# A change to a kernel

A Trainium2 kernel in raw Bass. Each change is traced through the code before it is run; then its result is given, and at the end why.

## The inputs

From the reference program:

~~~python
D_MODEL = 1024
BATCH = 1
SEQ = 256
DEPTH = 2
EPS = 1e-6
NEG_INF = -1e30
HEAD_DIM = 64
ATT_HEADS = 8
ATT_WIDTH = ATT_HEADS * HEAD_DIM
MOBA_BLOCK = 256
MOBA_TOPK = 3
MOBA_Q_CHUNK = 32
ROPE_THETA = 10000.0
CONV_WIDTH = 256
CONV_GROUPS = 4
CONV_KERNEL = 31
GLA_HEADS = 4
GLA_DK = 64
GLA_DV = 64
GLA_KWIDTH = GLA_HEADS * GLA_DK
GLA_VWIDTH = GLA_HEADS * GLA_DV
GLA_GATE_RANK = 16
GLA_TAU = 16.0
GLA_CHUNK = 64
MIX_WIDTH = ATT_WIDTH + CONV_WIDTH + GLA_VWIDTH
IN_WIDTH = 3 * ATT_WIDTH + 2 * CONV_WIDTH + 2 * GLA_KWIDTH + 2 * GLA_VWIDTH + GLA_GATE_RANK
D_FF = 2816
FFN_RES = 0.5
N_MOD = 9
DEPTH_2 = 4
N_MIXERS = 3
MEM_LEN = 256
DA_HEADS = 8
DA_QK_DIM = 64
DA_V_DIM = 2 * DA_QK_DIM
Q_BLOCK = 128
REL_BUCKETS = 32
REL_MAX_DIST = 128
HG_EXPAND = 128
HG_HEADS = D_MODEL // HG_EXPAND
HG_V_DIM = D_MODEL // HG_HEADS
HG_CHUNK = 64
SG_CHUNK = 128
SG_GROUPS = 8
SG_WIDTH = D_MODEL
SG_GROUP_DIM = SG_WIDTH // SG_GROUPS
CA_HEADS = 4
CA_HEAD_DIM = D_MODEL // CA_HEADS
def setup_inputs(seed=0):
    out = dict(first_inputs(seed))
    for name, value in second_inputs(seed + 1).items():
        if name != "x":
            out[name + "_2"] = value
    return out
def setup_inputs(seed=0):
    import zlib
    import numpy as np
    out = dict(_drawn_inputs(seed))
    spreads = {}
    factors = {'ffn1_norm': 2.807,
     'q_norm': 8.0,
     'k_norm': 8.0,
     'conv_b': 2.83,
     'conv_norm_g': 2.887,
     'conv_norm_b': 5.801,
     'gla_gate_b': 5.476,
     'gla_out_norm': 5.093,
     'ffn2_norm': 3.195,
     'norm_cross_2': 8.0,
     'norm_mem_2': 8.0,
     'norm_final_2': 2.819,
     'da_lk1_2': 3.573,
     'da_lk2_2': 6.297,
     'da_subln_2': 3.188,
     'hg_lower_bounds_2': 5.121,
     'hg_onorm_2': 6.033,
     'sg_vnorm_2': 8.0}
    for name, (base, spread) in spreads.items():
        noise = np.random.default_rng([zlib.crc32(name.encode()), seed]).standard_normal(out[name].shape)
        drawn = base * np.exp(spread * noise) if base else spread * noise
        out[name] = __import__('jax').numpy.asarray(drawn.astype(out[name].dtype))
    for name, factor in factors.items():
        out[name] = (out[name] * factor).astype(out[name].dtype)
    return out
~~~

## The kernel

This version passes the check below. Parts that the changes do not touch are left out, as marked.

~~~python
from contextlib import ExitStack
import numpy as np
import concourse.bass as bass
from concourse import mybir
F32 = mybir.dt.float32
F32R = mybir.dt.float32r
I32 = mybir.dt.int32
ALU = mybir.AluOpType
ACT = mybir.ActivationFunctionType
AX = mybir.AxisListType
P = 128
D = 1024
KT = D // P
S = 256
ST = S // P
DEPTH1 = 2
DEPTH2 = 4
DFF = 2816
STEPS = DFF // 256
HD = 64
EPS = 1e-6
NEG = -1e30
SLOTS = 4
UNIT = 2048
AHEAD = SLOTS - 1
N_MOD = 9
ADA_UNITS = N_MOD * D // 256
ADA_BUFS = 4
# ... lines 29 to 35 stand in the diff
                  ("level", 7 * 128), ("tril", 128), ("freq", 1), ("eps", 1), ("one", 1), ("bucket", 384)):
    CONST[_name] = (_at, _n)
    _at += _n
N_CONST = _at
N_RESIDENT = CONST["bucket"][0]
def shape_constants():
    c = np.zeros((P, N_CONST), np.float32)
    def put(name, a):
        at, n = CONST[name]
        c[:a.shape[0], at:at + n] = a
    i = np.arange(P)
    put("ident", np.eye(P))
    put("ones", np.ones((P, P)))
    put("block", (i[:, None] // HD == i[None, :] // HD).astype(np.float32))
    rope = np.zeros((P, P))
    for m in range(P):
        if m % HD < HD // 2:
            rope[m + HD // 2, m] = -1.0
        else:
            rope[m - HD // 2, m] = 1.0
    put("rope", rope)
    diagonal = np.where(i[None, :] <= i[:, None], 0.0, NEG)
    put("causal", np.concatenate([diagonal, np.zeros((P, P)), diagonal], 1))
    levels = []
    for n in range(7):
        m = 1 << n
        s, t = i[:, None], i[None, :]
        levels.append((s // (2 * m) == t // (2 * m)) & (s % (2 * m) < m) & (t % (2 * m) >= m))
    put("level", np.concatenate(levels, 1).astype(np.float32))
    put("tril", (i[None, :] <= i[:, None]).astype(np.float32))
    one_hot = np.zeros((BUCKETS + 1, 384), np.float32)
# ... lines 67 to 79 left out
    put("one", np.ones((P, 1)))
# ... lines 81 to 83 left out
    at = 0
# ... lines 85 to 95 left out
class Stage:
    def __init__(self, kind, i=None, gain=None, ready=None, bank=None, mod=None, source=None, free=None,
                 pos=None, reads=None, modnorm=None, units=None, src=None, name=None, l=None, mixer=None,
# ... lines 99 to 102 left out
        self.mod, self.source, self.free, self.pos = mod, source, free, pos
# ... lines 104 to 108 left out
class Unit:
    def __init__(self, pos, slot, use, read, what, cols=256, token_major=False, bank=True):
        self.pos, self.slot, self.use, self.read, self.bank = pos, slot, use, read, bank
        self.what, self.cols, self.token_major = what, cols, token_major
class Plan:
# ... lines 114 to 127 left out
    def columns(self, w, c0, n, what, token_major=False, cols=256, bank=True):
        view = w.rearrange("(k p) m -> p k m", p=P)
        return [self.unit(view[:, :, c0 + 256 * i:c0 + 256 * i + cols], KT * cols, (what, i), cols, token_major, bank)
                for i in range(n)]
    def ffn(self, w_in, w_out):
        self.slot = 0
        a_view = w_in.rearrange("(k p) m -> p k m", p=P)
        st = Stage(kind="ffn", uses=list(self.uses), reads=list(self.reads), pos=len(self.stream))
# ... lines 136 to 145 left out
        for j in range(1, STEPS):
# ... lines 147 to 149 left out
        out(STEPS - 1)
        self.slot = 0
        return st
def build(nc, a, out):
    ctx = ExitStack()
    with ctx:
        def sb(name, shape, dt=F32):
            return ctx.enter_context(nc.sbuf_tensor(name, shape, dt))
        def sem(name):
            return ctx.enter_context(nc.semaphore(name))
        raw = sb("raw", [P, SLOTS, UNIT])
        whi = sb("whi", [P, SLOTS, UNIT], F32R)
        wlo = sb("wlo", [P, SLOTS, UNIT], F32R)
        x = sb("x", [P, KT, S])
        hhi = sb("hhi", [P, KT, S], F32R)
        hlo = sb("hlo", [P, KT, S], F32R)
        mhi = sb("mhi", [P, KT, S], F32R)
        mlo = sb("mlo", [P, KT, S], F32R)
        ghi = sb("ghi", [P, 2, S], F32R)
        glo = sb("glo", [P, 2, S], F32R)
        con = sb("con", [P, N_RESIDENT])
        vec = sb("vec", [P, 4, P])
        mods = sb("mods", [P, 2 * N_MOD * KT])
        gain = sb("gain", [P, KT])
        scale_out = sb("scale_out", [P, KT])
        silu_c = sb("silu_c", [P, KT])
        taps = sb("taps", [P, DEPTH1, 2, CONV_K])
        rstd = sb("rstd", [P, 2, S])
        cs = sb("cs", [P, 2, S])
        gate_w = sb("gate_w", [P, DEPTH1, S])
        lower = sb("lower", [P, 2, KT])
        lam = sb("lam", [P, 16])
        stat = sb("stat", [P, 2, 16])
        W = sb("work", [P, 12288])
        ps = ctx.enter_context(nc.psum_tensor("ps", [P, 8, 512], F32))
        scratch = nc.dram_tensor("bias_rows", (P, 8, 384), F32, kind="Internal").ap()
        def const(name, rows=P):
            at, n = CONST[name]
            return con[0:rows, at:at + n]
        ident, ones, block = const("ident"), const("ones"), const("block")
        eps = const("eps")
        def col(name, i=0, n=1):
            tile, at = ROWS[name]
            return vec[:, tile, at + i:at + i + n]
        def work(at, *dims):
            n = int(np.prod(dims))
            v = W[:, at:at + n]
            if len(dims) == 2:
                return v.rearrange("p (a b) -> p a b", a=dims[0])
            if len(dims) == 3:
                return v.rearrange("p (a b c) -> p a b c", a=dims[0], b=dims[1])
            return v
        norm_x = work(0, KT, S)
        silu_a, product = work(2048, 2, S), work(2560, 2, S)
        tok = work(2048, ST, D)
        ada_acc, ada_raw = work(3584, 2, 256), work(4096, ADA_BUFS, KT, 256)
        rows = raw[:, 3, 0:512].rearrange("p (t c) -> p t c", t=4)
        conv_rows = raw[:, 3, 512:1024].rearrange("p (l c) -> p l c", l=DEPTH1)
        bucket = raw[:, 3, 1024:1408]
        pos_i = raw[:, 3, 1408:1664].bitcast(I32)
        bias_rows, bias_cols = raw[:, 3, 1664:1696], raw[:, 3, 1696:1704]
        bias_vec = raw[:, 3, 1664:2048]
        angle, turns, turned_sin, turned_cos = (raw[:, 2, 256 * n:256 * (n + 1)] for n in range(4))
        bias_line = raw[:, 2, 1024:1408]
        lb = raw[:, 2, 1408:1536].rearrange("p (n c) -> p n c", n=16)
        lam_in = raw[:, 2, 1536:2048].rearrange("p (n c) -> p n c", n=4)
        mq, mk, mv = work(0, 4, S), work(1024, 4, S), work(2048, ST, 512)
        m_s, m_pt = work(3072, 2, 384), work(3840, 2, 384)
        conv_h, conv_acc = work(3072, 2, S + CONV_K - 1), work(3072 + 2 * (S + CONV_K - 1), 2, S)
        m_sq, m_rs = work(4608, 512), work(5120, 512)
        m_t, m_rope = work(5632, 2, 512), work(6656, 512)
        c_q, c_k, c_f = work(7168, 2, S), work(7680, 2, S), work(8192, 2, S)
        c_v, c_r = work(8704, ST, S), work(9216, 2, S)
        c_A = work(9728, 4, 3 * P)
        gate_min, gate_abs, conv_sq = work(9728, 2, S), work(10240, 2, S), work(10752, 512)
        conv_y = work(11264, 2, S)
        c_g, conv_sig = conv_sq[:, 0:256], conv_y
        dq, dk, dv = work(0, KT, S), work(2048, KT, S), work(4096, ST, D)
        d_bias, d_s, d_pt = work(6144, 8, S), work(8192, 2, 2, 384), work(9728, 2, 384)
        d_sq, d_rs = work(10496, 512), work(11008, 512)
        hq, hk, hf, hv = work(0, KT, S), work(2048, KT, S), work(4096, KT, S), work(6144, ST, D)
        h_A = work(8192, 8, 3 * P)
        h_sq, h_rs, h_gate = work(4096, 512), work(4608, 512), work(2048, KT, S)
        su, sv = work(0, KT, S), work(2048, ST, D)
        s_wT, s_bias, s_w, s_t = work(4096, 8, P), work(5120, 8, P), work(6144, 8, P), work(7168, 2, 512)
        s_junk = work(8192, D)
        xk, xv, xq = work(2048, KT, S), work(4096, ST, D), work(6144, KT, S)
        x_p, x_pt = work(8192, 2, 512), work(9216, 2, 512)
        landed = [sem(f"unit_landed{i}") for i in range(SLOTS)]
# ... lines 239 to 242 left out
        q = {n: sem(n) for n in (
            "const_in mem_in token_in rows_in misc_in bias_out aux_in "
            "rows_turned misc_turned bias_mm vec_copied tok_turned tok_copied pro_v pro_s c_ready "
            "ada_sum ada_red ada_col "
# ... lines 247 to 253 left out
        ada_landed = [sem(f"ada_landed{i}") for i in range(ADA_BUFS)]
# ... lines 255 to 259 left out
        PRO = Lane("pro_v", "vec cols line pos ang sin_a sin_b sin_c sin_d sin_e sin_f sin cos_a cos_b cos_c "
# ... lines 261 to 271 left out
        def norm(name, i, ready, bank, mod=None, source=None):
            st = Stage(kind="norm", i=take("norm"), gain=(name, KT * i), ready=ready, bank=bank, mod=mod,
                       source=source, free=last_use[0], pos=len(plan.stream), reads=list(plan.reads),
# ... lines 275 to 341 left out
            ready = out_project(w_out)
            wkv = a["ca_w_kv_2"][i]
            kunits = project("cross", plan.columns(wkv, 0, 4, "xk"), src="mem")
            norm("norm_cross_2", i, ready, 4)
            vunits = project("cross", plan.columns(wkv, D, 4, "xv", token_major=True), src="mem")
            qunits = project("cross", plan.columns(a["ca_w_q_2"][i], 0, 4, "xq"))
            stages.append(Stage(kind="cross", units=kunits + vunits + qunits, last=qunits[-1], heads=take("heads", 4),
                                pairs=take("pairs", 4)))
            ready = out_project(a["ca_w_o_2"][i])
            norm("norm_ffn_2", i, ready, 4)
            ready = ffn(a["ffn_w_gu_2"][i], a["ffn_w_down_2"][i])
        norm("norm_final_2", 0, ready, 2, source="final")
        stages.append(Stage(kind="final"))
        current = None
        for st in stages:
            if st.kind == "norm" and st.source is None:
                current = st.i
            st.h = current
        n_norms = sum(st.kind == "norm" for st in stages)
        n_stream = len(plan.stream)
        def all_read(units):
            need = {}
            for u in units:
                if u.bank:
                    need[u.slot] = u.read + 1
            return [(read[s], n) for s, n in need.items()]
        def bank_read(u):
            return read[u.slot], u.read + 1
        def product_of(u):
            return used[u.slot], u.use + 1
        def split_ahead(split):
            at = [0]
            last = {}
            def ahead(pos):
                while at[0] < n_stream and at[0] <= pos + AHEAD:
                    s, use, _, size = plan.stream[at[0]]
                    if last.get(s, -1) >= max(pos, 0):
                        return
                    split(s, use, size)
                    last[s] = at[0]
                    at[0] += 1
            return ahead
        def tiles4(v, cols, keep=slice(None)):
            return v.rearrange("p (c t) -> p c t", t=cols)[:, keep, :]
        def ffn_pos(st, j):
            base = st.pos + 2 + 4 * (j - 1)
            return (st.pos, st.pos + 1, None, None) if j == 0 else (base, base + 1, base + 2, base + 3)
        def Lane_conv_s(l, k):
            return q["conv_s"], 4 * l + k
        def tree_base(n):
            return n
        SG_V = SG_T = 4
        MIX_F = (0, 20)
        def mixer_done(st):
            m = st.mixer
            if m.kind == "mix1":
                return [(q["conv_lo"], m.l + 1), (q["values_lo"], m.pairs + 4),
                        (q["tree_lo"], tree_base(m.tree) + 1)]
            if m.kind == "hgrn_out":
                return [(q["tree_lo"], tree_base(m.tree) + 4)]
            if m.kind == "sgu":
                return [(q["sgu_lo"], 4)]
            return [(q["values_lo"], m.pairs + 4)]
        def rows2(v):
            return v.rearrange("p (a b) -> p a b", a=2)
        def level_parts(v, m):
            return v.rearrange("p k (b h m) -> p (k b) h m", h=2, m=m)
        UPS = 1 + 3 * 7 - 1
        block_ = ctx.enter_context(nc.Block())
        @block_.sync
        def _(sp):
# ... lines 413 to 415 left out
            def stream(upto):
                while sent[0] < min(upto, n_stream):
# ... lines 418 to 429 left out
                    else:
                        load(landed[s], dst.rearrange("p (k m) -> p k m", k=KT), src)
                    sent[0] += 1
            def ada(u):
                l, w = divmod(u, ADA_UNITS)
                if u >= ADA_BUFS:
                    sp.wait_ge(q["ada_sum"], 8 * (2 * ((u - ADA_BUFS) // 2) + 2))
                view = a["ada_w"][l].rearrange("(k p) m -> p k m", p=P)
                load(ada_landed[u % ADA_BUFS], ada_raw[:, u % ADA_BUFS], view[:, :, 256 * w:256 * (w + 1)])
# ... lines 439 to 443 left out
            for st in stages:
                if st.kind == "prologue":
# ... lines 446 to 467 left out
                    for u in range(ADA_BUFS):
# ... lines 469 to 471 left out
                    for u in range(ADA_BUFS, 8):
# ... lines 473 to 477 left out
                elif st.kind == "ffn":
                    stream(st.pos + 2)
                    if st.ada:
                        u, per = st.ada
                        stream(st.pos + 2 + 4)
                        if st.i:
                            sp.wait_ge(q["norm_lo"], 8 * (st.h + 1))
                        for j in range(STEPS - 1):
                            stream(st.pos + 2 + 4 * min(j + 1, STEPS - 1))
                            for n in range(per[j]):
                                ada(u + n)
                            u += per[j]
                    stream(st.pos + 2 + 4 * (STEPS - 1) + 2)
                elif st.kind in ("project", "mix1", "out"):
                    if st.kind == "project" and st.name == "diff":
                        d = next(t for t in stages if t.kind == "diff" and t.units is st.units)
                        sp.wait_ge(q["ffn_lo"], STEPS * (3 + d.layer) + 1)
# ... lines 495 to 498 left out
                    if st.kind == "project" and st.name == "sgu":
                        sp.wait_ge(q["ffn_lo"], STEPS * 5 + 1)
                        load(q["aux_in"], s_w, a["sg_w_s_2"][0].rearrange("g t s -> t g s"))
                        load(q["aux_in"], s_bias, a["sg_b_s_2"][0].partition_broadcast(P))
                    stream(st.units[-1].pos + 1)
# ... lines 504 to 510 left out
        def _(pool):
            nc.gpsimd.memset(gate_w[96:128, :, :], 0.0).then_inc(q["pro_s"], 1)
            for s, use, _, size in plan.stream:
                if s in LO_ON_DVE:
# ... lines 515 to 521 left out
        def _(act):
# ... lines 523 to 528 left out
            ahead = split_ahead(round_hi)
            def prologue(st):
# ... lines 531 to 534 left out
                f(silu_c[:, :], col("c", 0, KT), ACT.Silu).then_inc(q["c_ready"], 1)
# ... lines 536 to 543 left out
            def start(st):
# ... lines 545 to 549 left out
                ahead(-1)
            def norm(st):
                i = st.i
                if i:
                    ahead(st.pos)
# ... lines 555 to 568 left out
                for k in range(KT):
# ... lines 570 to 576 left out
            def ffn(st):
                for j in range(STEPS):
                    pa, pb, o0, o1 = ffn_pos(st, j)
                    ahead(pa)
# ... lines 581 to 584 left out
                    ahead(pb)
                    if j:
                        ahead(o1)
# ... lines 588 to 591 left out
                ahead(ffn_pos(st, STEPS)[3] - 2)
# ... lines 593 to 605 left out
            def take_out(u):
                ahead(u.pos)
# ... lines 608 to 634 left out
            def mix1(st):
                us = st.units
                GA = 4 * st.l
                for n, u in enumerate(us):
# ... lines 639 to 657 left out
                    if 7 <= n <= 10:
                        ahead(us[n + 1].pos)
# ... lines 660 to 772 left out
            def outp(st):
                for u in st.units:
                    ahead(u.pos)
# ... lines 776 to 787 left out
        def _(dve):
            v = nc.vector
            stt, tt, ts = v.scalar_tensor_tensor, v.tensor_tensor, v.tensor_scalar
            def take_lo(s, use, size):
                if s not in LO_ON_DVE:
# ... lines 793 to 798 left out
            ahead = split_ahead(take_lo)
# ... lines 800 to 802 left out
            def prologue(st):
# ... lines 804 to 814 left out
                pro("pos", v.tensor_copy(angle, pos_i))
# ... lines 816 to 824 left out
                    pro(name + "_c", ts(turns, turns, magic, None, ALU.subtract))
                    pro(name + "_d", stt(dst, turns, -t1, angle, ALU.mult, ALU.add))
                    pro(name + "_e", stt(dst, turns, -t2, dst, ALU.mult, ALU.add))
                    pro(name + "_f", stt(dst, turns, -t3, dst, ALU.mult, ALU.add))
                    if shift:
                        pro(name + "_g", ts(dst, dst, turn / 4, None, ALU.add))
                    pro(name, ts(dst, dst, 3.1415925, -3.1415925, ALU.min, ALU.max))
                tt(lam_in[:, 0, :], lam_in[:, 0, :], lam_in[:, 1, :], ALU.mult)
                pro("lam_m", tt(lam_in[:, 2, :], lam_in[:, 2, :], lam_in[:, 3, :], ALU.mult))
                v.tensor_reduce(lam[:, 4:6], rows2(lam_in[:, 0, :]), AX.X, ALU.add)
                pro("lam_s", v.tensor_reduce(lam[:, 6:8], rows2(lam_in[:, 2, :]), AX.X, ALU.add))
                dve.wait_ge(q["c_ready"], 4)
                pro("lam_d", tt(lam[:, 0:2], lam[:, 10:12], lam[:, 8:10], ALU.subtract))
                for j in range(2):
                    m = ts(lam[:, j:j + 1], lam[:, j:j + 1], -LAM_INIT[j], None, ALU.add)
                pro("lam", m)
                for j in range(2):
                    ts(lam[:, 12 + j:13 + j], col("da_subln_2", j), 1.0 - LAM_INIT[j], None, ALU.mult)
                pro("cols_s", ts(lam[:, 14:16], col("q_norm", 0, 2), 0.125, None, ALU.mult))
                bounds = col("hg_lower_bounds_2", 0, 32).rearrange("p (n k) -> p n k", n=4)
                pro("mx_a", tt(lb[:, 0, :], bounds[:, 0, :], bounds[:, 1, :], ALU.max))
                pro("mx_b", tt(lb[:, 0, :], lb[:, 0, :], bounds[:, 2, :], ALU.max))
                pro("mx_c", tt(lb[:, 0, :], lb[:, 0, :], bounds[:, 3, :], ALU.max))
                pro("mx_d", tt(lb[:, 4:8, :], bounds, lb[:, 0:1, :].broadcast_to([P, 4, KT]), ALU.subtract))
                dve.wait_ge(q["c_ready"], 5)
                pro("sum_a", tt(lb[:, 12, :], lb[:, 8, :], lb[:, 9, :], ALU.add))
                pro("sum_b", tt(lb[:, 12, :], lb[:, 12, :], lb[:, 10, :], ALU.add))
                pro("sum_c", tt(lb[:, 12, :], lb[:, 12, :], lb[:, 11, :], ALU.add))
                pro("inv", v.reciprocal(lb[:, 13, :], lb[:, 12, :]))
                pro("e0", tt(lb[:, 14, :], lb[:, 8, :], lb[:, 13, :], ALU.mult))
                pro("e1", tt(lb[:, 15, :], lb[:, 9, :], lb[:, 13, :], ALU.mult))
                pro("lb_a", tt(lower[:, 0, :], lb[:, 14, :], lb[:, 15, :], ALU.add))
                pro("lb", tt(lower[:, 0, :], lower[:, 0, :], lb[:, 14, :], ALU.subtract))
                pro("lb_rest", ts(lower[:, 1, :], lower[:, 0, :], -1.0, 1.0, ALU.mult, ALU.add))
            def ada_pair(u):
                for c in range(2):
                    dve.wait_ge(ada_landed[(u + c) % ADA_BUFS], 16 * ((u + c) // ADA_BUFS + 1))
                if u > 1:
                    dve.wait_ge(q["ada_red"], u)
                for k in range(KT):
                    for c in range(2):
                        w, acc = ada_raw[:, (u + c) % ADA_BUFS, k, :], ada_acc[:, c, :]
                        if k == 0:
                            m = ts(acc, w, silu_c[:, 0:1], None, ALU.mult)
                        else:
                            dve.wait_ge(q["ada_sum"], 8 * u + 2 * k + c - 1)
                            m = stt(acc, w, silu_c[:, k:k + 1], acc, ALU.mult, ALU.add)
                        m.then_inc(q["ada_sum"], 1)
            def ada_columns(u0, u1, batch):
                dve.wait_ge(q["ada_red"], u1)
                for l in range(DEPTH1):
                    a0, a1 = max(2 * u0, 72 * l), min(2 * u1, 72 * (l + 1))
                    if a0 < a1:
                        m = tt(mods[:, a0:a1], ps[:, 3, a0:a1], vec[:, 2 + l, a0 - 72 * l:a1 - 72 * l], ALU.add)
                m.then_inc(q["ada_col"], 1)
                dve.wait_ge(q["ada_col"], batch)
            def start(st):
                dve.wait_ge(q["c_ready"], 1)
                dve.wait_ge(q["tok_turned"], 8)
                for u in range(0, 8, 2):
                    ada_pair(u)
                ada_columns(0, 8, 1)
                ahead(-1)
            def norm(st):
                i = st.i
                if i:
                    ahead(st.pos)
                name, at = st.gain
                if st.mod is not None:
                    l, n = st.mod
                    sc = 72 * l + 8 * (3 * n + 1)
                    dve.wait_ge(q["norm_t"], 8 * i)
                    stt(gain[:, :], mods[:, sc:sc + 8], 1.0, col(name, at, KT), ALU.add, ALU.mult)\
                        .then_inc(q["norm_gain"], 1)
                    dve.wait_ge(q["norm_gain"], st.modnorm + 1)
                dve.wait_ge(q["norm_rs"], i + 1)
                for k in range(KT):
                    g = gain[:, k:k + 1] if st.mod is not None else col(name, at + k)
                    stt(norm_x[:, k, :], x[:, k, :], g, rstd[:, 1, :], ALU.mult, ALU.mult).then_inc(q["norm_t"], 1)
                if st.source == "final":
                    return
                hi, lo = (mhi, mlo) if st.source == "mem" else (hhi, hlo)
                for k in range(KT):
                    shift = 0.0
                    if st.mod is not None:
                        c = 72 * l + 24 * n + k
                        shift = mods[:, c:c + 1]
                    dve.wait_ge(q["norm_hi"], 8 * i + k + 1)
                    stt(lo[:, k, :], norm_x[:, k, :], shift, hi[:, k, :].bitcast(F32), ALU.add, ALU.subtract)\
                        .then_inc(q["norm_lo"], 1)
            def ffn(st):
                lo0 = STEPS * st.i
                for j in range(STEPS):
                    pa, pb, o0, o1 = ffn_pos(st, j)
                    ahead(pb)
                    dve.wait_ge(read[0], st.reads[0] + j + 1)
                    dve.wait_ge(used[1], st.uses[1] + j + 1)
                    if lo0 + j > 0:
                        dve.wait_ge(q["ffn_lo"], lo0 + j)
                    tt(product, silu_a, rows2(ps[:, 1, :]), ALU.mult).then_inc(read[1], 1)
                    if j:
                        ahead(o1)
                    dve.wait_ge(q["ffn_hi"], lo0 + j + 1)
                    tt(glo[:, :, :], product, ghi[:, :, :].bitcast(F32), ALU.subtract).then_inc(q["ffn_lo"], 1)
                    if st.ada and j < STEPS - 1:
# ... lines 930 to 936 stand in the diff
                if st.mod:
                    l, n = st.mod
                    c = 72 * l + 8 * (3 * n + 2)
                    if 4 * st.i > 0:
                        dve.wait_ge(q["x_new"], 4 * st.i)
                    ts(scale_out[:, :], mods[:, c:c + 8], 0.5, None, ALU.mult).then_inc(q["ffn_scale"], 1)
                    dve.wait_ge(q["ffn_scale"], st.i + 1)
                dve.wait_ge(used[3], st.uses[3] + STEPS)
                for p in range(4):
                    if st.mod:
                        for t in range(2):
                            k = 2 * p + t
                            m = stt(x[:, k, :], ps[:, 4 + p, 256 * t:256 * t + 256], scale_out[:, k:k + 1], x[:, k, :],
                                    ALU.mult, ALU.add)
# ... lines 951 to 956 stand in the diff
                    dve.wait_ge(*product_of(u))
                    if st.mod:
                        l, k3 = st.mod
                        for t in range(2):
                            k = 2 * n + t
                            c = 72 * l + 8 * (3 * k3 + 2) + k
                            m = stt(x[:, k, :], ps[:, u.slot, 256 * t:256 * t + 256], mods[:, c:c + 1], x[:, k, :],
                                    ALU.mult, ALU.add)
                    else:
                        m = tt(x[:, 2 * n:2 * n + 2, :], x[:, 2 * n:2 * n + 2, :], rows2(ps[:, u.slot, :]), ALU.add)
                    m.then_inc(read[u.slot], 1)
            COPIES = {
                "c_v": lambda i: c_v, "mv": lambda i: mv[:, :, 256 * i:256 * i + 256],
                "dv": lambda i: dv[:, :, 256 * i:256 * i + 256], "hv": lambda i: hv[:, :, 256 * i:256 * i + 256],
                "xv": lambda i: xv[:, :, 256 * i:256 * i + 256],
            }
            def take_out(u):
                ahead(u.pos)
                name, i = u.what
                if name == "hf":
                    dve.wait_ge(*bank_read(u))
                    for k in (2 * i, 2 * i + 1):
                        ts(hf[:, k, :], hf[:, k, :], lower[:, 1, k:k + 1], lower[:, 0, k:k + 1], ALU.mult, ALU.add)
                        m = ts(hk[:, k, :], hk[:, k, :], lower[:, 1, k:k + 1], None, ALU.mult)
                    m.then_inc(q["mix_f"], 1)
                if name in COPIES:
                    dve.wait_ge(*product_of(u))
                    v.tensor_copy(COPIES[name](i), rows2(ps[:, u.slot, :])).then_inc(read[u.slot], 1)
            def project(st):
                for u in st.units:
# ... lines 987 to 1264 left out
        def _(pe):
            mm = nc.tensor.matmul
# ... lines 1267 to 1271 left out
                pe.wait_ge(lo_done[u.slot], u.use + 1)
            def product(dst, w, xh, xl, first, last):
                wh, wl = w
                mm(dst, wh, xh, start=first, stop=False)
                mm(dst, wh, xl, start=False, stop=False)
                return mm(dst, wl, xh, start=False, stop=last)
            def tiles(slot, cols=256):
                return [t[:, slot, 0:KT * cols].rearrange("p (k m) -> p k m", k=KT) for t in (whi, wlo)]
            def h_parts(src):
                return (mhi, mlo) if src == "mem" else (hhi, hlo)
            def unit(u, src, h, extra=()):
                weights(u)
                if u.read > 0:
                    pe.wait_ge(read[u.slot], u.read)
                for e in extra:
                    pe.wait_ge(*e)
                if src == "mem":
                    pe.wait_ge(q["norm_lo"], 8)
                xh, xl = h_parts(src)
                th, tl = tiles(u.slot, u.cols)
                for m in range(u.cols // P if not u.token_major else ST):
                    for k in range(KT):
                        if src == "h" and h is not None and m == 0:
                            pe.wait_ge(q["norm_lo"], 8 * h + k + 1)
                        c = slice(P * m, P * m + P)
                        dst = ps[:, u.slot, 256 * m:256 * m + 256]
                        if u.token_major:
                            first, last = k == 0, k == KT - 1
                            mm(dst, xh[:, k, c], th[:, k, :], start=first, stop=False)
                            mm(dst, xh[:, k, c], tl[:, k, :], start=False, stop=False)
                            o = mm(dst, xl[:, k, c], th[:, k, :], start=False, stop=last)
                        else:
                            o = product(dst, (th[:, k, c], tl[:, k, c]), xh[:, k, :], xl[:, k, :], k == 0, k == KT - 1)
                o.then_inc(used[u.slot], 1)
            def ada_pair(u):
                pe.wait_ge(q["ada_sum"], 8 * (u + 2))
                for c in range(2):
                    for t in range(2):
                        at = 2 * (u + c) + t
                        dst = ps[:, 3, at:at + 1] if isinstance(u, int) else ps[:, 3, bass.ds(at, 1)]
                        o = mm(dst, ada_acc[:, c, P * t:P * t + P], ones[:, 0:1], start=True, stop=True)
                o.then_inc(q["ada_red"], 2)
            def turn_tokens(n):
                for p in range(4):
                    if n:
                        pe.wait_ge(q["tok_copied"], p + 1)
                        pe.wait_ge(q["norm_ln"], 1)
                    for kk in range(2):
                        for t in range(ST):
                            at = 256 * kk + P * t
                            k = 2 * p + kk
                            o = turn(ps[:, 4 + p, at:at + P], tok[:, t, P * k:P * k + P])
                    o.then_inc(q["tok_turned"], 1)
            def prologue(st):
                pe.wait_ge(q["const_in"], 16)
                pe.wait_ge(q["mem_in"], 16)
                turn_tokens(0)
                n_rows = sum(2 if r in ("q_norm", "k_norm", "gla_out_norm") else 1 for r in ROWS)
                pe.wait_ge(q["rows_in"], 16 * n_rows)
                for t, n in enumerate((128, 105, 72, 72)):
                    o = turn(ps[:, 0, 128 * t:128 * t + n], rows[0:n, t, :])
                o.then_inc(q["rows_turned"], 1)
                pe.wait_ge(q["misc_in"], 16 * 9)
                for n in range(4):
                    turn(ps[:, 1, 32 * n:32 * n + CONV_K], conv_rows[0:CONV_K, n // 2, P * (n % 2):P * (n % 2) + P])
                turn(ps[0:BUCKETS, 1, 128:136], bias_rows[0:8, :]).then_inc(q["misc_turned"], 1)
                pe.wait_ge(*PRO.at(0, "cols"))
                mm(ps[0:8, 0, 0:384], bias_cols[0:BUCKETS + 1, :], bucket[0:BUCKETS + 1, :], start=True,
                   stop=True).then_inc(q["misc_turned"], 1)
            def start(st):
                pe.wait_ge(q["token_in"], 16)
                turn_tokens(1)
                for u in range(0, 8, 2):
                    ada_pair(u)
            def norm(st):
                if st.bank < SLOTS:
                    if st.reads[st.bank] > 0:
                        pe.wait_ge(read[st.bank], st.reads[st.bank])
                for p in range(4):
                    pe.wait_ge(q["norm_sq"], 4 * st.i + p + 1)
                    for k in (2 * p, 2 * p + 1):
                        o = mm(ps[:, st.bank, 0:S], ones, norm_x[:, k, :], start=k == 0, stop=k == KT - 1)
                o.then_inc(q["norm_ss"], 1)
            def ffn(st):
                U, R = st.uses, st.reads
                lo0 = STEPS * st.i
                def weights_of(slot, n):
                    pe.wait_ge(hi_done[slot], U[slot] + n + 1)
                    pe.wait_ge(lo_done[slot], U[slot] + n + 1)
                def ab(slot, n, first=False):
                    weights_of(slot, n)
                    if not (isinstance(n, int) and R[slot] + n == 0):
                        pe.wait_ge(read[slot], R[slot] + n)
                    th, tl = tiles(slot)
                    for m in range(2):
                        for k in range(KT):
                            if first and m == 0:
                                pe.wait_ge(q["norm_lo"], 8 * st.h + k + 1)
                            c = slice(P * m, P * m + P)
                            o = product(ps[:, slot, 256 * m:256 * m + 256], (th[:, k, c], tl[:, k, c]), hhi[:, k, :],
                                        hlo[:, k, :], k == 0, k == KT - 1)
                    o.then_inc(used[slot], 1)
                def outs(n, first=False, last=False):
                    pe.wait_ge(q["ffn_lo"], n + (lo0 + 1))
                    for t in range(2):
                        weights_of(2 + t, n)
                        for m in range(KT):
                            w = (whi[:, 2 + t, P * m:P * m + P], wlo[:, 2 + t, P * m:P * m + P])
                            dst = ps[:, 4 + m // 2, 256 * (m % 2):256 * (m % 2) + 256]
                            for i, (a_, b_) in enumerate(((w[0], ghi), (w[0], glo), (w[1], ghi))):
                                o = mm(dst, a_, b_[:, t, :], start=first and t == 0 and i == 0 and m % 2 == 0,
                                       stop=last and t == 1 and i == 2 and m % 2 == 1, skip_group_check=True)
                        o.then_inc(used[2 + t], 1)
                ab(0, 0, first=True)
                ab(1, 0)
                def step(n, first=False):
                    ab(0, n + 1)
                    ab(1, n + 1)
                    outs(n, first)
                u0, per = st.ada or (0, 10 * (0,))
                for n in range(2):
                    step(n, n == 0)
                    for u in range(u0 + sum(per[:n]), u0 + sum(per[:n + 1]), 2):
                        ada_pair(u)
                with pe.Fori(2, STEPS - 1) as n:
                    step(n)
                    if st.ada:
                        ada_pair(u0 + per[0] + per[1] - 4 + 2 * n)
                outs(STEPS - 1, last=True)
            def project(st):
                for n, u in enumerate(st.units):
                    unit(u, st.src, st.h, st.free if n == 0 else ())
            def group_sum(g, bank, src, what):
                pe.wait_ge(q["gn_sq"], g + 1)
                mm(ps[:, bank, :], what, src, start=True, stop=True).then_inc(q["gn_ss"], 1)
            def level(st, L, Q, K, heads, dst, part):
                base = UPS * st.tree
                if L:
                    pe.wait_ge(q["level_up"], base + (1 if L == 1 else 3 * L - 3))
                for h in range(heads):
                    rows_, tile = part(h)
                    d = dst(h, L)
                    if L == LEVELS - 1:
                        o = mm(d[:, 0:P], K[rows_, tile, 0:P], Q[rows_, tile, P:S], start=True, stop=True)
                        continue
                    for t in range(ST):
                        c = slice(P * t, P * t + P)
                        o = mm(d[:, c], K[rows_, tile, c], Q[rows_, tile, c], start=True, stop=True)
                o.then_inc(q["level_mm"], 1)
            def over_tokens(dst, V, cols, A):
                mm(dst[:, 0:S], V[:, 0, cols], A[:, 0:S], start=True, stop=False)
                return mm(dst[:, P:S], V[:, 1, cols], A[:, S:S + P], start=False, stop=True)
            def mix1(st):
                us, l = st.units, st.l
                for n, u in enumerate(us):
                    extra = [(q["gn_out"], st.gn + n - 9)] if n >= 10 else []
                    unit(u, "h", st.h, extra)
                    if n == 2:
                        pe.wait_ge(*bank_read(us[1]))
                        for t in range(2):
                            o = mm(ps[:, 7, 256 * t:256 * t + 256], gate_w[96:128, l, P * t:P * t + P],
# ... lines 1433 to 1442 left out
                mm(ps[:, 5, :], block, conv_acc, start=True, stop=True).then_inc(q["conv_mm"], 1)
                pe.wait_ge(q["conv_v"], 2 * l + 1)
                pe.wait_ge(q["conv_s"], 4 * l + 1)
                mm(ps[:, 5, :], block, conv_sq, start=True, stop=True).then_inc(q["conv_mm"], 1)
# ... lines 1447 to 1453 left out
                for j in range(8 + 3):
                    if j < 8:
# ... lines 1456 to 1459 left out
                        mm(d[:, 0:P], mq[rows_, tile, 0:P], mk[rows_, tile, 0:P], start=True, stop=True)
                        mm(d[:, P:384], mq[rows_, tile, P:S], mk[rows_, tile, :], start=True, stop=True)\
# ... lines 1462 to 1486 left out
            def rope(st, b):
# ... lines 1488 to 1492 left out
                mm(ps[:, 6 + b % 2, :], const("rope"), m_t[:, b % 2, :], start=True, stop=True)\
# ... lines 1494 to 1501 left out
            def diff(st):
                for w_, c in all_read(st.units):
                    pe.wait_ge(w_, c)
                for j in range(8 + 4):
                    if j < 8:
                        pe.wait_ge(q["masked"], st.masked + j - 1)
                        for c in range(2):
                            rows_ = slice(HD * c, HD * c + HD)
                            d = ps[:, (4, 0)[j % 2] + c, :]
                            mm(d[:, 0:P], dq[rows_, j, 0:P], dk[rows_, j, 0:P], start=True, stop=True)
                            o = mm(d[:, P:384], dq[rows_, j, P:S], dk[rows_, j, :], start=True, stop=True)
# ... lines 1513 to 1523 left out
                    if j >= 5 and j % 2:
                        g = st.gn + (j - 5) // 2
                        pe.wait_ge(q["gn_ln"], g)
                        group_sum(g, 2, d_sq, ones)
# ... lines 1528 to 1535 left out
            def hgrn_out(st):
                pe.wait_ge(q["level_cp"], LEVELS * (st.tree + 1))
                for pair in range(4):
# ... lines 1539 to 1543 left out
                    group_sum(st.gn + pair, 6, h_sq, ones)
            def sgu(st):
# ... lines 1546 to 1553 left out
                for p in range(4):
                    if p >= 2:
                        pe.wait_ge(q["sgu_v"], SG_T + 2 * p - 3)
                    for n in range(2):
                        g = 2 * p + n
                        for t in range(ST):
                            at = 256 * n + P * t
                            o = mm(ps[:, 6 + p % 2, at:at + P], sv[:, t, P * g:P * g + P], s_wT[:, g, :], start=True,
                                   stop=True)
                    o.then_inc(q["sgu_mm"], 1)
            def cross(st):
                for w_, c in all_read(st.units):
                    pe.wait_ge(w_, c)
                for j in range(4 + 3):
                    if j < 4:
                        J = st.heads + j
                        pe.wait_ge(q["exped"], J - 1)
                        for t in range(ST):
                            for k in range(2):
                                o = mm(ps[:, (4, 0)[j % 2], 256 * t:256 * t + 256], xq[:, 2 * j + k, P * t:P * t + P],
# ... lines 1574 to 1578 left out
                    if j >= 3:
# ... lines 1580 to 1582 left out
                        for n in range(2):
                            for k in range(ST):
                                c = 256 * h + P * n
                                o = mm(ps[:, (7, 3)[h % 2], 256 * n:256 * n + 256], xv[:, k, c:c + P],
# ... lines 1587 to 1617 left out
~~~

## The check

Each version is built for the chip and then run in the instruction-level simulator with its race detector on. The run must end, and the outputs must be finite and agree with the reference within bounds. A version can fail by a data race, a semaphore race, a deadlock, NaN or inf, wrong values, a read of memory that it has not written, or a refusal by the build. The simulator fills memory that was never written with NaN and refuses most reads of bytes that still belong to an earlier tile.

## Change 1, to the kernel above

~~~diff
--- before.py
+++ after.py
@@ -29,7 +29,7 @@
 CONV_K = 31
 TAU = 16.0
 BUCKETS = 32
-LO_ON_DVE = ()
+LO_ON_DVE = (0, 1, 2, 3)
 CONST = {}
 _at = 0
 for _name, _n in (("ident", 128), ("ones", 128), ("block", 128), ("rope", 128), ("causal", 384),
@@ -930,7 +930,6 @@
                         u0, per = st.ada
                         for u in range(u0 + sum(per[:j]), u0 + sum(per[:j + 1]), 2):
                             ada_pair(u)
-                ahead(ffn_pos(st, STEPS)[3] - 2)
                 if st.ada:
                     u0, per = st.ada
                     ada_columns(u0, u0 + sum(per), st.i + 2)
@@ -951,6 +950,7 @@
                     else:
                         m = tt(x[:, 2 * p:2 * p + 2, :], x[:, 2 * p:2 * p + 2, :], rows2(ps[:, 4 + p, :]), ALU.add)
                     m.then_inc(q["x_new"], 1)
+                ahead(ffn_pos(st, STEPS)[3] - 2)
             def outp(st):
                 for n, u in enumerate(st.units):
                     ahead(u.pos)
~~~

### Trace

1. The diff, hunk by hunk.
 - `LO_ON_DVE` goes from `()` to `(0, 1, 2, 3)`. This selects who makes the low part (`wlo`) of each weight slot; it touches `wlo`, `raw`, `whi` and `lo_done` for four slots, in the Pool loop and in the Vector `take_lo`.
 - In Vector `ffn`, the `ahead(ffn_pos(st, STEPS)[3] - 2)` after the j loop, before `ada_columns`, is removed.
 - The same call is added after the loop over `p` that increments `x_new`.

2. Who makes the low parts? Pool walks `for s, use, _, size in plan.stream` and tests `if s in LO_ON_DVE`; Vector tests `if s not in LO_ON_DVE`. The bodies are left out, but the tests are complementary, and the name gives the listed slots to Vector. The low parts now come only from Vector's `ahead(...)` calls, so the place of each call matters. The tensor side waits with `pe.wait_ge(lo_done[slot], U[slot] + n + 1)`.

3. Stream positions of one ffn, with base B = `st.pos` and STEPS = 2816 // 256 = 11. `ffn_pos` gives j=0: B, B+1. j=1: B+2, B+3 for slots 0, 1, and B+4, B+5 for the outs of step 0 on slots 2, 3. j=10: B+38, B+39, and B+40, B+41 for outs(9). The final `out(STEPS - 1)` adds B+42 (slot 2) and B+43 (slot 3). `ffn_pos(st, 11)[3] - 2` = B+45-2 = B+43, so the moved call names exactly the last unit.

4. Vector's `ahead` for the first trips. It stops when `at[0] > pos + 3` or when `last.get(s, -1) >= max(pos, 0)`.
 - j=0, `ahead(B+1)`: B and B+1 are covered; B+2 (slot 0, last B) is allowed, and ab(0,0) needs nothing later from Vector; B+3 (slot 1, last B+1) stops it.
 - j=1, `ahead(B+3)`: B+3, B+4, B+5 and B+6 (slot 0, last B+2) are allowed. `ahead(B+5)`: B+7, then B+8 (slot 2, last B+4). B+8 must follow outs(0), which waits for `ffn_lo` at lo0+1. Vector gave that in j=0, so no cycle. B+9 (slot 3, last B+5) stops it.

5. A middle trip, j=5: positions B+18 to B+21. `ahead(B+19)` admits B+21 (slot 3, last B+17), which follows outs(3) and needs `ffn_lo` = lo0+4, already given. `ahead(B+21)` admits up to B+24 (slot 2, last B+20), which follows outs(4) and needs lo0+5, given in j=4. B+25 is stopped by last[3] = B+21. The loop itself runs with Vector as the maker.

6. The last trip, j=10. `ahead(B+39)` brings the list through B+41 and B+42 is considered: its slot 2 has last B+40, which is not below 39, so it stops there. `ahead(B+41)`: B+42 has last[2] = B+40 < B+41, so it is split. B+43 is slot 3 with last[3] = B+41 >= B+41, so `return`. After the loop B+43 has no low part.

7. Does anything cover B+43 before it is needed? After the j loop come `ada_columns` (no `ahead`; its `ada_red` count comes from the tensor steps before outs(10)), the `ffn_scale` part, then `dve.wait_ge(used[3], st.uses[3] + STEPS)`. The call that would split B+43 now stands after the `p` loop behind this wait.

8. Who meets that wait? `used[3]` rises once per `outs` at t=1, so count uses[3]+11 needs outs(10), t=1. There `weights_of(3, 10)` waits `lo_done[3]` >= U[3]+11. The eleventh slot-3 unit of this ffn is B+43. Its low part is made only by Vector, whose in-order stream stands at `used[3]` >= U[3]+11. The Trainium skill's ScalarE, VectorE and DVE queue account (PSUM page) calls the queue strict FIFO, so no later split can pass the wait. The cycle is closed: Vector waits for tensor, tensor waits for Vector. Scalar's own `ahead(ffn_pos(st, STEPS)[3] - 2)` supplies only `hi_done`, which does not help.

9. Could the moved call have been harmless in another setting? With `LO_ON_DVE = ()` Pool made B+43 independently and the call did nothing useful, so only the two edits together close the cycle. It holds at the first ffn and on every schedule.

10. Remaining places. The final `ahead` in `outp` and `take_out` is called before each `product_of(u)` wait, so those shapes do not repeat the fault. The body of `take_lo` and its waits are left out; whether it orders each read of `whi` and `raw` cannot be read here, and no printed line shows a race before the first ffn ends.

11. Weighing: the certain fault is the cycle over `used[3]` and `lo_done[3]` at the end of the first ffn. No value is wrong before it, since each earlier unit is split ahead of its product. The forecast is that the run stops with Vector and tensor waiting on each other.

Verdict before the run: it deadlocks (chance of passing: 3 in 100).

### Result

The version deadlocked.

~~~text
DeadlockException: Deadlock detected!
simulate(): machine quiescent with 17 timeline(s) still parked — deadlock:
  core 0 I-11078: parked on SemWait { wait: SyncWait { sync_type: semaphore, id: 109, ant_name: Some("unit_lo1"), wait_mode: sem_ge_imm, wait_value: Some(2), wait_reg: None }, receive_overhead_ns: 12 }
  core 0 I-134: parked on SemWait { wait: SyncWait { sync_type: semaphore, id: 109, ant_name: Some("unit_lo1"), wait_mode: sem_ge_imm, wait_value: Some(2), wait_reg: None }, receive_overhead_ns: 0 }
  core 0 I-1910: parked on SemWait { wait: SyncWait { sync_type: semaphore, id: 101, ant_name: Some("unit_landed1"), wait_mode: sem_ge_imm, wait_value: Some(48), wait_reg: None }, receive_overhead_ns: 4 }
  core 0 I-26704: parked on SemWait { wait: SyncWait { sync_type: semaphore, id: 96, ant_name: Some("barrier_Pool_Activation_PE_DVE_SP_gather"), wait_mode: sem_ge_imm, wait_value: Some(4), wait_reg: None }, receive_overhead_ns: 8 }
  core 0 I-5632: parked on SemWait { wait: SyncWait { sync_type: semaphore, id: 137, ant_name: Some("ada_red"), wait_mode: sem_ge_imm, wait_value: Some(10), wait_reg: None }, receive_overhead_ns: 7 }
[cut]
~~~

## Trying a fix

The message shows an earlier cycle than step 8's. `ada_red` >= 10 is Vector's wait in `ada_pair(10)`; `start` supplied only 8. Being there with `unit_lo1` at 1 means, likely, `per[0]` > 2, in trip j=0. Tensor gives 10 in `ada_pair(8)`, after `ab(1, 1)` in step 0, which needs `lo_done[1]` >= 2: unit B+3, stopped in `ahead(B+1)`. The other `unit_lo1` waiter and `unit_landed1` >= 48 (third load) are likely Sync and Scalar behind it; the message is cut. `LO_ON_DVE` set it off. Trip j=1 stops before B+9 likewise. A repair must split all units of tensor step j before Vector's pairs: `ahead` at the first position of j+1 reaches its fourth. Step 8's B+43 cycle would follow, so that call moves back.

~~~diff
--- before.py
+++ after.py
@@ -929,6 +929,8 @@
                     if st.ada and j < STEPS - 1:
                         u0, per = st.ada
+                        ahead(ffn_pos(st, j + 1)[0])
                         for u in range(u0 + sum(per[:j]), u0 + sum(per[:j + 1]), 2):
                             ada_pair(u)
+                ahead(ffn_pos(st, STEPS)[3] - 2)
                 if st.ada:
                     u0, per = st.ada
@@ -951,5 +953,4 @@
                         m = tt(x[:, 2 * p:2 * p + 2, :], x[:, 2 * p:2 * p + 2, :], rows2(ps[:, 4 + p, :]), ALU.add)
                     m.then_inc(q["x_new"], 1)
-                ahead(ffn_pos(st, STEPS)[3] - 2)
             def outp(st):
                 for n, u in enumerate(st.units):
~~~

In trip 0 Vector now splits B+3 to B+5, in trip 1 B+9, after `ffn_lo` and before the pairs; Scalar reaches the same units at the start of the next trip, and Sync streams them before that trip's ada loads. B+43 precedes the `used[3]` wait. The risk is left-out code: the waits of `take_lo`, and the `ahead` calls of the mixers on Vector, which may hide another cycle. The printed orders close, so a pass is somewhat likelier than not. Chance of passing: 70 in 100.

The patched version passed the check.

The run confirms that both cycles are absent with the three edits together, on the simulator and not on a chip; none was run alone, so the B+43 cycle was never met. It cures the fault; Vector still makes all low parts. It gives up the later place of the last `ahead`. "must split all units of tensor step j before Vector's pairs" is too wide: only a trip's second pair needs them, and trips 2 to 9 have one. The "likely" reading of Sync and Scalar rests on left-out lines. Whether trip j=1 needed B+9 before its pairs is not shown either, since `per[1]` is not printed.

## Why change 1 failed

The rule, from the code: an in-order producer may not wait for a consumer's later step before it has made that step's input. Vector's second pair of a trip waits for a tensor pair that follows the whole of `step(j)`. `LO_ON_DVE = ()` protected these lines, since Pool split independently of Vector's place in its trip. Real semaphores would hang the chip too.

The trace in hindsight. The trace reached the outcome by another cause, a later cycle that the failing run never met. Step 8 decided it; its B+43 arithmetic is sound. The patched version makes that call before the `used[3]` wait.

Step 4 saw B+3 stopped but left out the `ada_pair` calls of j=0. Step 5, "The loop itself runs with Vector as the maker", is false: it stalls at j=0. Step 9, "It holds at the first ffn and on every schedule", is false as the event met. Its "only the two edits together close the cycle" fits the B+43 cycle alone; the cycle that was met needs only the `LO_ON_DVE` edit, since the moved call is reached after j=0. Steps 4 and 5 say that `last` stops B+9 and B+25, but the bound `at[0] <= pos + AHEAD` ends the loop first, with the same result. Step 11, "each earlier unit is split ahead of its product", is false: B+3 is not. Step 2 rested on left-out bodies; the run supports it. The values of `per` are not printed, but the wait for 10 with `unit_lo1` below 2 shows a second pair in trip 0: in trip 1 `ahead(B+3)` would have split B+3 before it.

To carry over. When the making of a buffer moves onto an in-order engine that also waits for other work, walk the first trip with every wait between two producing calls, and check that none needs a consumer step fed by the later call.
